# A change to a kernel

A Trainium2 kernel in Tile. Each change is traced through the code before it is run; then its result is given, and at the end why.

## The inputs

From the reference program:

~~~python
D_MODEL = 1024
BATCH = 1
SEQ = 512
DEPTH = 2
CTX_LEN = 256
GRID_W = 64
HEAD_DIM = 64
D_MIX = D_MODEL
N_GROUPS = 4
GROUP_W = D_MIX // N_GROUPS
EPS = 1e-6
ROPE_BASE = 10000.0
SWA_HEADS = GROUP_W // HEAD_DIM
SWA_KV_HEADS = SWA_HEADS // 2
SWA_WINDOW = 128
SWA_BLOCK = 128
SWA_Q = SWA_HEADS * HEAD_DIM
SWA_KV = SWA_KV_HEADS * HEAD_DIM
SWA_COLS = SWA_Q + 2 * SWA_KV
RET_HEADS = GROUP_W // HEAD_DIM
RET_W = RET_HEADS * HEAD_DIM
RET_CHUNK = 128
RET_EPS = 1e-5
RET_COLS = 4 * RET_W
RWKV_HEADS = GROUP_W // HEAD_DIM
RWKV_W = RWKV_HEADS * HEAD_DIM
RWKV_DECAY_LORA = 64
RWKV_A_LORA = 64
RWKV_GATE_LORA = 128
RWKV_EPS = 64e-5
RWKV_COLS = 3 * RWKV_W + RWKV_DECAY_LORA + RWKV_A_LORA + RWKV_GATE_LORA
MLA_HEADS = GROUP_W // HEAD_DIM
MLA_Q_LORA = 256
MLA_KV_LORA = 128
MLA_NOPE = 64
MLA_ROPE = 32
MLA_V = HEAD_DIM
MLA_QK = MLA_NOPE + MLA_ROPE
MLA_BLOCK = 128
MLA_COLS = MLA_Q_LORA + MLA_KV_LORA + MLA_ROPE
N_IN = SWA_COLS + RET_COLS + RWKV_COLS + MLA_COLS
~~~

The reference program's inputs, by name, type and shape:

~~~text
x: float32 [1, 512, 1024]
c: float32 [1, 1024]
ctx: float32 [1, 256, 1024]
c_ctx: float32 [1024]
ada_w: float32 [2, 1024, 6144]
ada_b: float32 [2, 6144]
pre_mix_g: float32 [2, 1024]
post_mix_g: float32 [2, 1024]
pre_mlp_g: float32 [2, 1024]
post_mlp_g: float32 [2, 1024]
w_in: float32 [2, 1024, 2976]
w_out: float32 [2, 1024, 1024]
swa_sink: float32 [2, 4]
ret_gn_g: float32 [2, 256]
rwkv_mu: float32 [2, 1024]
rwkv_w0: float32 [2, 2, 256]
rwkv_w_up: float32 [2, 2, 64, 256]
rwkv_a0: float32 [2, 2, 256]
rwkv_a_up: float32 [2, 2, 64, 256]
rwkv_g_up: float32 [2, 128, 256]
rwkv_kk: float32 [2, 256]
rwkv_ka: float32 [2, 256]
rwkv_rk: float32 [2, 4, 64]
rwkv_gn_g: float32 [2, 256]
mla_q_norm_g: float32 [2, 256]
mla_w_uq: float32 [2, 256, 384]
mla_kv_norm_g: float32 [2, 128]
mla_w_ukv: float32 [2, 128, 512]
mlp_w1: float32 [2, 1024, 4096]
mlp_w2: float32 [2, 4096, 1024]
~~~

## The kernel

This version passes the check below. Parts that the changes do not touch are left out, as marked.

~~~python
from contextlib import ExitStack
from itertools import chain
import numpy as np
import concourse.bass as bass
import concourse.tile as tile
from concourse import mybir
F32 = mybir.dt.float32
F32R = mybir.dt.float32r
BF16 = mybir.dt.bfloat16
AF = mybir.ActivationFunctionType
ALU = mybir.AluOpType
AX = mybir.AxisListType
PSUM = bass.MemoryType.PSUM
DRAM = bass.MemoryType.DRAM
DM = 1024
TC, TL, T = 256, 512, 768
# ... lines 17 to 23 left out
RW_R, RW_K, RW_V, RW_WD, RW_GD = 12, 14, 16, 18, 19
# ... lines 25 to 28 left out
def const_arrays():
    f = np.float32
    p = np.arange(128)
    same = (p[:, None] // 64) == (p[None, :] // 64)
# ... lines 33 to 46 left out
    L = 1
# ... lines 48 to 64 left out
    def rope(n_tok, d_rot):
# ... lines 66 to 70 left out
        ax, half, fr = d // d_ax, (d // (d_ax // 2)) % 2, d % (d_ax // 2)
# ... lines 72 to 74 left out
    cd, sd = rope(TL, 32)
# ... lines 76 to 91 left out
def merge(*streams):
    live = [[g, 0.0, float(tot)] for g, tot in streams]
    while live:
        z = min(live, key=lambda z: z[1] / z[2])
# ... lines 96 to 99 left out
def in_proportion(*streams):
    live = [[g, 0.0, float(tot)] for g, tot in streams]
    while live:
        z = min(live, key=lambda z: z[1] / z[2])
# ... lines 104 to 106 left out
            yield c
        except StopIteration:
            live.remove(z)
def run_all(g):
# ... lines 111 to 117 stand in the diff
        self.uid = 0
    def mm(self, ps, lhsT, rhs, start, stop):
        self.nc.tensor.matmul(ps, lhsT, rhs, start=start, stop=stop)
    def tp(self, ps, x, ident):
        self.nc.tensor.matmul(ps, x, ident, start=True, stop=True, is_transpose=True)
    def rebank(self, one, two):
        self.pairs, self.free_banks = one, {1: list(range(one)), 2: list(two)}
    def pr(self, n=512):
        b = self.free_banks[1].pop(0)
        return self.ps[:, 512 * b:512 * b + n]
# ... lines 128 to 132 left out
    def done(self, ps):
        b = ps.offset % 4096 // 512
        if b < self.pairs:
            self.free_banks[1].append(b)
        else:
# ... lines 138 to 143 stand in the diff
        return self.mp.tile([128, n], F32, tag="wr", name=name, bufs=2)
    def row(self, name):
        return self.D(name).rearrange("p h x -> p (h x)")[:, 0:1024]
    def cc(self, name, rows=slice(0, 128)):
        o, n = self.coff[name]
        return self.cst[rows, o:o + n]
    def split(self, hi, lo, src, lo_eng=None, pin=False):
        ins = self.nc.scalar.copy(hi, src)
# ... lines 152 to 157 left out
    def rsqrt_small(self, ss, n, eps):
        nc = self.nc
        k = ss.shape[1]
        r = self.mp.tile([128, k], F32, tag="rs", name="rs", bufs=4)
        nc.gpsimd.tensor_scalar(r, ss, 1.0 / n, eps, ALU.mult, ALU.add)
        nc.gpsimd.tensor_tensor(r, r, self.mhalf[:, 0:1].broadcast_to([128, k]), ALU.pow)
        return r
    def head_sums(self, squares, tiles, mul, add, add_op):
        nc, nb, nt = self.nc, len(squares), len(tiles)
        ps = self.pr(2 * nt * nb)
        p4 = ps.rearrange("p (q r t) -> p q r t", q=nb, r=2)
        for i, t in enumerate(tiles):
            for p in range(nb):
                self.mm(p4[:, p, :, i], squares[p][:, 128 * t:128 * t + 128], self.cc("sel2"), True, True)
# ... lines 172 to 181 left out
    def on_channels(self, col, n, tiles):
        ps = self.ptok()
        m = 128 // n
        for t in tiles:
            for j in range(n):
                self.mm(ps[m * j:m * j + m, 128 * t:128 * t + 128], col(j, t).broadcast_to([128, m]), self.cc("ident"), True, True)
        return ps
    def run(self):
        tc = self.tc
        with ExitStack() as es:
            en = es.enter_context
            self.cp = en(tc.tile_pool(name="const", bufs=1))
            self.mp = en(tc.tile_pool(name="main", bufs=1))
            self.ps = en(tc.tile_pool(name="psum", bufs=1, space=PSUM)).tile([128, 4096], F32, name="ps")
            self.rebank(4, (4, 6))
            self.dr = en(tc.tile_pool(name="dram", bufs=1, space=DRAM))
# ... lines 198 to 202 left out
                self.mlp(l, l == 0)
    def start(self):
        nc, I = self.nc, self.I
# ... lines 206 to 212 stand in the diff
        self.mhalf = self.cp.tile([128, 1], F32, name="mhalf")
        nc.vector.memset(self.mhalf, -0.5)
        self.ones32 = self.cp.tile([128, 32], F32, name="ones32")
        nc.vector.memset(self.ones32, 1.0)
        ps = self.pr(32)
        self.tp(ps, rows, self.cc("ident", slice(0, 32))[:, :32])
        th = self.cp.tile([128, 16], F32, name="cth")
        cs = self.cp.tile([128, 32], F32, name="ccs")
        nc.vector.tensor_copy(cs, ps)
        self.done(ps)
        nc.scalar.activation(th, cs[:, 0:16], AF.Tanh, scale=0.5)
        nc.vector.tensor_scalar(th, th, 0.5, 0.5, ALU.mult, ALU.add)
        self.sil = self.cp.tile([128, 8, 32], F32, name="sil")
        nc.vector.memset(self.sil, 0.0)
        nc.vector.tensor_tensor(self.sil[:, :, 0:2].rearrange("p k s -> p s k"), cs[:, 0:16].rearrange("p (s k) -> p s k", s=2),
                                th.rearrange("p (s k) -> p s k", s=2), ALU.mult)
        self.sel4 = self.cp.tile([128, 2], F32, name="sel4")
        nc.vector.tensor_reduce(self.sel4, self.cc("ident").rearrange("p (g s) -> p s g", s=32)[:, 0:2], axis=AX.X, op=ALU.add)
        self.mod = [self.dr.tile([2, 6 * DM], F32, name=f"mod{l}") for l in range(2)]
        self.xs = [self.dr.tile([T, DM], F32, name=f"xs{i}") for i in range(3)]
# ... lines 233 to 241 left out
        self.hT = [self.D("hT", F32R) for _ in range(8)]
        m = self.cp.tile([128, 32], F32, tag="modc", name="modc", bufs=1)
        A = self.cp.tile([128, 2, 8], F32, tag="modA", name="modA", bufs=1)
        m4 = m.rearrange("p (s w k) -> p s w k", s=2, w=2)
        b2 = cs[:, 16:32].rearrange("p (w k) -> p w k", w=2)
        ada = {}
        def load(k):
            ada[k] = [self.B("adaw") for _ in range(2)]
            for h in range(2):
                nc.sync.dma_start(ada[k][h], I["ada_s"][k][:, 1024 * h:1024 * h + 1024])
        def modulation(k):
            ps = self.pr(256)
# ... lines 254 to 260 stand in the diff
            for w in range(2):
                self.mm(ps[:, 2 * w:2 * w + 2], rows[:, 128 * w:128 * w + 128], self.sel4, True, True)
            nc.vector.tensor_tensor(m4[:, :, :, k].rearrange("p s w -> p w s"), ps.rearrange("p (w s) -> p w s", w=2),
                                    b2[:, :, k:k + 1].broadcast_to([128, 2, 2]), ALU.add)
# ... lines 265 to 277 left out
    def second_constants(self):
        nc, I = self.nc, self.I
        self.prm.append(self.params(1))
        self.msk = self.cp.tile([128, 3, 128], BF16, name="msk")
        nc.sync.dma_start(self.msk, I["c_mask"])
# ... lines 283 to 289 stand in the diff
        t = self.cp.tile([128, n], F32, name=f"prm{l}")
        nc.vector.tensor_copy(t, ps)
        self.done(ps)
        d, o = {}, 0
        for nm, c in PRM:
            d[nm] = t[:, o:o + c]
            o += c
        ex = self.cp.tile([128, 26], F32, name=f"prx{l}")
# ... lines 298 to 305 left out
        sk = self.cp.tile([128, 8], F32, name=f"sink{l}")
# ... lines 307 to 310 left out
    def ada(self, parts, n):
        nc, I = self.nc, self.I
        if n == 768:
            acc, ring = [[x[:, i] for i in range(2)] for x in (self.D("aacc"), self.D("aw"))]
        else:
            x = self.D("ada").rearrange("p h (q c) -> p (h q) c", c=n)
            acc, ring = [[x[:, i] for i in j] for j in ((0, 1), (2, 3))]
        at = [(l, c0, k) for l, c0 in parts for k in range(8)]
        def load(i):
            l, c0, k = at[i]
# ... lines 321 to 323 left out
        for i, (l, c0, k) in enumerate(at):
# ... lines 325 to 336 left out
            ps = self.pr(h)
            cuts = [(s, slice(64 * s + 32 * j, 64 * s + 32 * j + 32), h * j) for s in range(2) for j in range(2)]
            for s, r, c in cuts:
                self.mm(ps[r], self.ones32, acc[s][:, c:c + h], True, True)
                nc.sync.dma_start(bias[r], I["ada_b"][l, c0 + c:c0 + c + h].partition_broadcast(32))
# ... lines 342 to 344 left out
            for s, r, c in cuts:
                nc.sync.dma_start(self.mod[l][s:s + 1, c0 + c:c0 + c + h], bias[r.start:r.start + 1])
# ... lines 347 to 349 left out
    def modulation(self, l, gname, src):
        nc = self.nc
        m = self.cp.tile([128, 32], F32, tag="modc", name="modc", bufs=1)
        nc.vector.tensor_copy(m.rearrange("p (s g q) -> p s g q", s=2, g=4), src)
        A = self.cp.tile([128, 2, 8], F32, tag="modA", name="modA", bufs=1)
        m4 = m.rearrange("p (s w k) -> p s w k", s=2, w=2)
        for s in range(2):
            nc.vector.scalar_tensor_tensor(A[:, s], m4[:, s, 1], 1.0, self.prm[l][gname], ALU.add, ALU.mult)
        return A, m4
# ... lines 359 to 365 stand in the diff
        self.tp(ps, rows, self.cc("ident", slice(0, 32))[:, :32])
        mod = self.modulation(l, gname, ps.rearrange("p (s g q) -> p s g q", s=2, g=4))
        self.done(ps)
        return mod
    def x_norm(self, x, xhat, sq):
        nc = self.nc
        ss = self.mp.tile([128, 1], F32, tag="ss", name="ss", bufs=4)
# ... lines 373 to 375 left out
    def make_hT(self, hT, xh, mod, tl, room, blocks=range(8)):
# ... lines 377 to 379 left out
        cs = slice(t0, t0 + n)
        for k in blocks:
            ps = self.pr(n)
            for t in tl:
                self.tp(ps[:, 128 * t - t0:128 * t - t0 + 128], xh[t][:, 128 * k:128 * k + 128], self.cc("ident"))
# ... lines 385 to 388 left out
            hi, lo = hT[k][:, 0, cs], hT[k][:, 1, cs]
# ... lines 390 to 424 left out
    def mixers(self, l, emit):
# ... lines 426 to 428 left out
        for nm, n in (("swa", 4), ("mla", 3), ("ret", 8)):
            self.sp[nm] = self.dr.tile([n, 128, T], F32, name=f"sp_{nm}{l}")
# ... lines 431 to 438 left out
    def in_spilled(self, l, hT, emit):
# ... lines 440 to 506 left out
        yield from ahead("kpe", kpe())
        o = stage()
        nc.scalar.copy(o[0:32], ps[32:64])
# ... lines 510 to 512 left out
        for g in range(2):
            yield from block(SWA_Q + g, s["swa"][g], False, 0.125)
        yield from block(SWA_K, s["swa"][2], True, 1.0)
        yield from block(SWA_V, s["swa"][3], True, 1.0)
        for b in range(2):
            yield from block(RET_Q + b, s["ret"][b], False, 1.0)
            yield from block(RET_K + b, s["ret"][2 + b], True, 0.125)
            yield from block(RET_G + b, s["ret"][4 + b], False, 1.0)
            yield from block(RET_V + b, s["ret"][6 + b], True, 1.0)
    def attention(self, l, emit):
        merge((self.rw.tail(), 16.0), (self.mla_prep(l, emit), 14e3), (self.swa_prep(l, emit), 4e3))
        self.rebank(2, (2, 4, 6))
        rest = chain(self.rw.finish(), self.ret(l, emit), self.w_out(l, 0))
# ... lines 526 to 532 stand in the diff
        nm = mp.tile([128, 4], F32, tag="nm", name="nm", bufs=6)
        nc.vector.tensor_reduce(nm[:, 0:1], ps[:, :n], axis=AX.X, op=ALU.max, negate=True)
        if nsink is not None:
            nc.vector.tensor_tensor(nm[:, 0:1], nm[:, 0:1], nsink, ALU.min)
        else:
            nc.vector.tensor_tensor(nm[:, 0:1], nm[:, 0:1], scale, ALU.mult)
        p = self.B("prob")
        nc.scalar.activation(p[:, :n], ps[:, :n], AF.Exp, bias=nm[:, 0:1], scale=1.0 if scale is None else scale,
                             accum_out=nm[:, 1:2])
        self.done(ps)
        if nsink is not None:
            nc.scalar.activation(nm[:, 2:3], nm[:, 0:1], AF.Exp, bias=sink)
            nc.vector.tensor_tensor(nm[:, 1:2], nm[:, 1:2], nm[:, 2:3], ALU.add)
        nc.vector.reciprocal(nm[:, 3:4], nm[:, 1:2])
        nc.vector.tensor_scalar(p[:, :n], p[:, :n], nm[:, 3:4], None, ALU.mult)
        return p
    def transposed(self, p, n):
        pt = self.B("pt")
        nb = n // 128
        cuts = [0, nb] if nb <= 4 else [0, nb // 2, nb]
        for a, b in zip(cuts, cuts[1:]):
            ps = self.pr()
            for j in range(a, b):
                self.tp(ps[:, 128 * (j - a):128 * (j - a) + 128], p[:, 128 * j:128 * j + 128], self.cc("ident"))
            if a:
                self.nc.vector.tensor_copy(pt[:, 128 * a:128 * b], ps[:, :128 * (b - a)])
            else:
                self.nc.scalar.copy(pt[:, 128 * a:128 * b], ps[:, :128 * (b - a)])
# ... lines 561 to 590 left out
    def mla_prep(self, l, emit):
        nc, I = self.nc, self.I
# ... lines 593 to 595 left out
        qd, kw, ws, sq, rp, rt, mv = [self.D("mla") for _ in range(7)]
        kvd, wukv, wuq, sqk = kw[:, 0], kw[:, 1, 0:512], ws[:, 0].rearrange("p (k c) -> p k c", k=2), ws[:, 1]
        rk, tmp, kpe = rp[:, 0], rp[:, 1, 0:512], mv[:, 0]
        C, S = rt[:, 0, 0:512], rt[:, 1, 0:512]
# ... lines 600 to 645 left out
        half = [slice(0, 64), slice(64, 128)]
# ... lines 647 to 680 left out
    def mla(self, l, emit):
# ... lines 682 to 689 left out
        def values(key, pts, nk):
# ... lines 691 to 694 left out
            po = self.pr(128)
# ... lines 696 to 703 left out
    def swa_prep(self, l, emit):
        nc, I, s = self.nc, self.I, self.sp
# ... lines 706 to 714 left out
        C, S = rt[:, 0, 0:512], rt[:, 1, 0:512]
# ... lines 716 to 720 left out
        half = [slice(0, 64), slice(64, 128)]
# ... lines 722 to 741 left out
    def swa(self, l, emit):
        d = self.prm[l]
        qs, kh, kl, v = self.swt
        blocks = lambda t: [0, 1] + ([b for b in (t - 1, t, t + 1) if 2 <= b < 6] if t >= 2 else [])
        def scores(key, j):
# ... lines 747 to 756 left out
            if t >= 2:
                products(ps[:, 256:n], slice(128 * kb[2], 128 * kb[-1] + 128), False)
                ms = [(i, 1 if b == t - 1 else 2) for i, b in enumerate(kb) if b >= 2 and b != t]
# ... lines 760 to 763 left out
        def values(key, pts, n):
# ... lines 765 to 769 left out
            po = self.pr(128)
# ... lines 771 to 777 left out
    def ret(self, l, emit):
        nc, I = self.nc, self.I
        d, s = self.prm[l], self.sp
        c0 = 0 if emit else 2
# ... lines 782 to 786 left out
        for hp in range(2):
            qk, qd, gv = [self.D("ret") for _ in range(3)]
# ... lines 789 to 815 left out
            pu = self.pb()[:, 0:T]
# ... lines 817 to 820 left out
            S, U = cjx(self.B("rS")[:, 0:T]), cjx(pu)
# ... lines 822 to 831 left out
            for j in range(2):
                r = slice(64 * j, 64 * j + 64)
                ps = self.ptok()
                for c in range(c0, 6):
                    cs = slice(128 * c, 128 * c + 128)
# ... lines 837 to 845 left out
            po = self.ptok()
            for c in range(c0, 6):
                cs = slice(128 * c, 128 * c + 128)
# ... lines 849 to 872 left out
    def closing(self, l, which, src, dst, mod, hT, room):
# ... lines 874 to 896 left out
        def step(t, y=None, add=None, free=False):
# ... lines 898 to 934 left out
    def out(self, l, emit):
        nc = self.nc
        tiles = [2, 3, 4, 5] + ([0, 1] if emit else [])
# ... lines 938 to 941 left out
        def half(t, nh):
            if t not in yp:
                yp[t] = self.pb()
            ps = yp[t][:, 512 * nh:512 * nh + 512]
            ts_ = slice(128 * t, 128 * t + 128)
            for j, key in enumerate(self.ORDER):
                y, w = self.y[key], self.wo[nh, j]
                self.mm(ps, y[:, 0, ts_], w[:, 0], j == 0, False)
                self.mm(ps, y[:, 0, ts_], w[:, 1], False, False)
                self.mm(ps, y[:, 1, ts_], w[:, 0], False, j == 7)
        tile_of = lambda d: lambda t: d[128 * t:128 * t + 128]
        step = self.closing(l, (2048, "post_mix_g"), lambda t: self.x_src(l, t), tile_of(self.xs[2 * l]), mod, self.hT,
# ... lines 954 to 962 left out
    def mlp(self, l, emit):
        nc, I = self.nc, self.I
        tiles = [2, 3, 4, 5] + ([0, 1] if emit else [])
# ... lines 966 to 1010 left out
        def down(sc, f, wd, after=None):
            for t in tiles:
# ... lines 1013 to 1017 left out
                for nh, b in order:
                    cs = slice(512 * nh, 512 * nh + 512)
# ... lines 1020 to 1060 left out
        for i, _ in enumerate(body()):
# ... lines 1062 to 1067 left out
class Rwkv:
    def __init__(self, K, l, emit):
        self.K, self.l, self.emit = K, l, emit
        self.nc, self.mp, self.d = K.nc, K.mp, K.prm[l]
    def project(self, hT):
        K, nc, mp, d = self.K, self.nc, self.mp, self.d
        I, l = K.I, self.l
# ... lines 1075 to 1080 left out
        self.wa, self.wa2 = wa[:, 0], wa[:, 1]
        v = K.D("rwv")
        a0 = 0 if self.emit else 256
        blocks = [(2, RW_K, True, "k"), (3, RW_K + 1, True, "k"), (6, RW_WD, True, "wa"), (0, RW_R, False, "r"),
# ... lines 1085 to 1120 left out
        K.late = None
        norm = None
        for i, (b, c0, full, nm) in enumerate(blocks):
# ... lines 1124 to 1166 left out
            if nm == "v":
                nc.sync.dma_start(self.dv[b % 2][:, a0:], dst[:, a0:])
            if (nm, b) == ("k", 3):
                norm = self.normalise()
                next(norm)
            if (nm, b) == ("k", 2):
# ... lines 1173 to 1176 left out
        self.vt = K.D("rwvt").rearrange("p a (b q x) -> p (a b) q x", q=2, x=64)
        for c in range(0, 12, 4):
            pv = K.pr(512).rearrange("p (c q x) -> p c q x", c=4, q=2)
            for j in range(4):
                for p in range(2):
                    for par in range(2):
                        rr = slice(64 * par, 64 * par + 64)
                        K.mm(pv[rr, j, p, :], v[rr, p, 64 * (c + j):64 * (c + j) + 64], K.cc("cent", rr)[:, rr], True, True)
            nc.scalar.copy(self.vt[:, c:c + 4], pv)
            K.done(pv)
    def tables(self):
        K, nc, mp = self.K, self.nc, self.mp
        I, l = K.I, self.l
        two = lambda nm: [x[:, 512 * i:512 * i + 512] for x in [K.B(nm)] for i in range(2)]
        self.wup, self.w0 = two("wup")
        nc.sync.dma_start(self.wup[0:64].rearrange("p (d c) -> p d c", d=2), I["rwkv_w_up"][l].rearrange("d p c -> p d c"))
        nc.sync.dma_start(self.wup[64:128].rearrange("p (d c) -> p d c", d=2), I["rwkv_a_up"][l].rearrange("d p c -> p d c"))
# ... lines 1194 to 1209 stand in the diff
        self.ta, self.kt = two("tak")
# ... lines 1211 to 1219 stand in the diff
        for p in range(2):
            nc.vector.tensor_scalar(self.kh[:, p], self.k[:, p], d["rwkv_kk"][:, p:p + 1], None, ALU.mult)
            nc.scalar.activation(sq[:, p], self.kh[:, p], AF.Square)
        yield
        r = K.head_sums([sq[:, 0], sq[:, 1]], list(range(6)), 1.0, 1e-12, ALU.max)
# ... lines 1225 to 1231 stand in the diff
        nc.sync.dma_start(dd.rearrange("q r (t x) -> (q r t) x", x=128), rr)
        for p in range(2):
            for j in range(2):
                nc.sync.dma_start(sq[64 * j:64 * j + 64, p], dd[p, j].partition_broadcast(64))
        for p in range(2):
            nc.vector.tensor_tensor(self.kh[:, p], self.kh[:, p], sq[:, p], ALU.mult)
    def iclr(self, tiles, ta):
        K, nc = self.K, self.nc
        ps = K.pr(512).rearrange("p (d q x) -> p d q x", d=2, q=2)
        ta = ta.rearrange("p (d q x) -> p d q x", d=2, q=2)
        for dr in range(2):
# ... lines 1243 to 1248 left out
    def bonus(self, t):
        K, nc, d = self.K, self.nc, self.d
        ts_ = slice(128 * t, 128 * t + 128)
        bo = self.bo.rearrange("p (d q x) -> p d q x", d=2, q=2)
        for dr in range(2):
            nc.sync.dma_start(bo[:, dr], self.dkt[dr][:, :, ts_])
        yield 0.1
        tf = bo[:, 0]
        nc.vector.tensor_tensor(tf, tf, bo[:, 1], ALU.add)
        ps = K.pr(256)
        for p in range(2):
            nc.vector.scalar_tensor_tensor(tf[:, p], tf[:, p], d["rwkv_rk"][:, p:p + 1], self.r[:, p, ts_], ALU.mult, ALU.mult)
            K.mm(ps[:, 128 * p:128 * p + 128], K.cc("ones64"), tf[:, p], True, True)
        nc.scalar.copy(bo[:, 1], ps.rearrange("p (q x) -> p q x", q=2))
        K.done(ps)
        nc.sync.dma_start(self.ds[:, :, ts_].rearrange("q p x -> p q x"), bo[:, 1])
        yield 1
    def front(self, u, tiles, un):
        K, nc, mp, d = self.K, self.nc, self.mp, self.d
        has_r = self.emit or u >= 2
        tsl = [slice(128 * t, 128 * t + 128) for t in tiles]
        ps = K.pr(512)
        for dr in range(2):
            K.mm(ps[:, 256 * dr:256 * dr + 256], self.wa[0:64, tsl[dr]], self.wup[0:64, 256 * dr:256 * dr + 256], True, True)
        lw = self.lw
        nc.vector.tensor_tensor(lw, ps, self.w0, ALU.add)
        K.done(ps)
        nc.scalar.activation(lw, lw, AF.Tanh, scale=0.5)
        nc.gpsimd.tensor_scalar(lw, lw, -0.5 * C_DEC, -0.5 * C_DEC, ALU.mult, ALU.add)
        ps = K.pr(512)
        for dr in range(2):
            for p in range(2):
                o = 256 * dr + 128 * p
                K.mm(ps[:, o:o + 128], lw[:, o:o + 128], K.cc("trif" if dr == 0 else "trib"), True, True)
        E = self.E.rearrange("p d q c x -> p (d q c) x")
        nc.scalar.activation(E[:, :, 1:65], ps.rearrange("p (z x) -> p z x", x=64), AF.Exp)
        Ei = self.Ei.rearrange("p (z x) -> p z x", x=64)
        nc.scalar.activation(Ei, ps.rearrange("p (z x) -> p z x", x=64), AF.Exp, scale=-1.0)
        K.done(ps)
        wc = mp.tile([128, 2, 2, 2, 1], F32, tag="wc", name="wc", bufs=3)
        nc.gpsimd.tensor_scalar(wc[:, 0], self.E[:, 0, :, :, 64:65], 1.0, None, ALU.mult)
        nc.gpsimd.tensor_scalar(wc[:, 1], self.E[:, 1, :, :, 1:2], 1.0, None, ALU.mult)
        yield 1.5
        ta = self.iclr(tiles, self.ta)
        ch = lambda x, dr: x[:, :, tsl[dr]].rearrange("p q (c x) -> p q c x", c=2)
        KR = K.B("KR").rearrange("p (d q c w x) -> p d q c w x", d=2, q=2, c=2, w=2)
        for dr in range(2):
            o = 0 if dr == 0 else 2
            nc.vector.tensor_tensor(KR[:, dr, :, :, 0], self.E[:, dr, :, :, o:o + 64], ch(self.kh, dr), ALU.mult)
            if has_r:
                nc.vector.tensor_tensor(KR[:, dr, :, :, 1], self.E[:, dr, :, :, 1:65], ch(self.r, dr), ALU.mult)
            else:
                nc.gpsimd.memset(KR[:, dr, :, :, 1], 0.0)
        yield 1.5
        BK = K.B("BK").rearrange("p (d q c w x) -> p d q c w x", d=2, q=2, c=2, w=2)
# ... lines 1304 to 1306 left out
        for dr in range(2):
# ... lines 1308 to 1310 left out
        bk = BK.rearrange("p d q c w x -> p (d q c) w x")
        fl = lambda x: x.rearrange("p d q (c x) -> p (d q c) x", c=2)
        for par in range(2):
            rr = slice(64 * par, 64 * par + 64)
            (nc.gpsimd if par else nc.vector).tensor_tensor(bk[rr, :, par], fl(kt)[rr], Ei[rr], ALU.mult)
# ... lines 1316 to 1343 stand in the diff
        for par in range(2):
            rr = slice(64 * par, 64 * par + 64)
            pt = K.pr(512).rearrange("p (d z x) -> p d z x", d=2, x=64)
            for dr in range(2):
                for c in range(2):
                    for p in range(2):
                        K.tp(pt[:, dr, 2 * c + p], BK[rr, dr, p, c].rearrange("p a x -> p (a x)"), K.cc("ident", rr)[:, rr])
# ... lines 1351 to 1398 stand in the diff
        for z in range(4):
# ... lines 1400 to 1410 stand in the diff
        xn = un["xn"] = self.xn[u % 2]
        for dr in range(2):
# ... lines 1413 to 1419 stand in the diff
    def steps(self, u, tiles, un):
        K, nc, mp = self.K, self.nc, self.mp
        G, KR, Tt, xn, wc = un["G"], un["KR"], un["T"], un["xn"], un["wc"]
        emit = self.emit or u >= 2
        hv = [slice(0, 64), slice(64, 128)]
        dps = [(dr, p) for dr in range(2) for p in range(2)]
        v4 = lambda a: a.rearrange("p (d q x) -> p d q x", d=2, q=2)
        P1, S = self.P1, self.S
        for step in range(2):
            cs = [step, 1 - step]
# ... lines 1430 to 1443 stand in the diff
            nc.scalar.copy(P1[hv[1], 1], p1[hv[1]])
            for dr in range(2):
                for par in range(2):
                    K.mm(pu[hv[1 - par], dr], xn[:, dr, cs[dr], 1 - par], P1[:, :, dr, par], True, True)
            nc.vector.tensor_copy(T3[hv[0], 1], pu[hv[0]])
            nc.scalar.copy(T3[hv[1], 0], pu[hv[1]])
            K.done(bank)
            yield 2
            bank = K.pr()
            pn, po = v4(bank[:, 0:256]), v4(bank[:, 256:512])
            last = u == 5 and step == 1
            if not last:
                for dr, p in dps:
                    for par, r in enumerate(hv):
                        K.mm(pn[r, dr, p], Tt[:, par, dr, 2 * cs[dr] + p], T3[:, par, dr, p], True, True)
            if emit:
                for dr, p in dps:
                    c = cs[dr]
                    if S is not None:
# ... lines 1463 to 1476 stand in the diff
                if S is None:
                    for par, r in enumerate(hv):
                        nc.gpsimd.tensor_scalar(Sn[r, par], tmp[r], 1.0, None, ALU.mult)
                else:
                    for par, r in enumerate(hv):
                        for dr in range(2):
                            nc.gpsimd.tensor_tensor(Sn[r, par, dr], S[r, par, dr], wb(r, dr), ALU.mult)
                        nc.vector.tensor_tensor(Sn[r, par], Sn[r, par], tmp[r], ALU.add)
                S = Sn
            K.done(bank)
            yield 2
        self.S = S
    def recur(self):
        orders = [[0, 1, 2, 3, 4, 5], [1, 0, 5, 4, 3, 2]]
        self.tiles = tiles = [(orders[0][u], orders[1][u]) for u in range(6)]
        self.un = un = [{} for _ in range(6)]
        self.S = None
        done = {4: [3, 4], 5: [2, 5]}
        if self.emit:
# ... lines 1496 to 1502 stand in the diff
            if u < 5:
                work.append((self.front(u + 1, tiles[u + 1], un[u + 1]), 6.3))
            yield from in_proportion(*work)
            for t in done.get(u, []):
                yield from self.bonus(t)
    def tail(self):
        yield from self.steps(5, self.tiles[5], self.un[5])
    def finish(self):
        K, nc, d = self.K, self.nc, self.d
        tq0 = 0 if self.emit else 256
        segs = [LAT, CTX] if self.emit else [LAT]
        sx = K.D("fin")
# ... lines 1515 to 1517 left out
        for p in range(2):
            (of, ob), (bo, bs) = ([x[:, 0], x[:, 1]] for x in [K.D("fin") for _ in range(2)])
            nc.sync.dma_start(of[:, tq0:], self.do[0][:, p, tq0:])
            nc.sync.dma_start(ob[:, tq0:], self.do[1][:, p, tq0:])
            nc.sync.dma_start(bo[:, tq0:], self.dv[p][:, tq0:])
            nc.sync.dma_start(bs[:, tq0:], self.ds[p][:, tq0:])
            nc.gpsimd.tensor_tensor(bo[:, tq0:], bo[:, tq0:], bs[:, tq0:], ALU.mult)
            nc.vector.tensor_tensor(of[:, tq0:], of[:, tq0:], ob[:, tq0:], ALU.add)
            sq = K.B("fsq")
            nc.scalar.activation(sq[:, tq0:T], of[:, tq0:], AF.Square)
            yield 500
            rs = yield from K.head_rstd(sq, list(range(tq0 // 128, 6)), 1.0 / 64, 64e-5, ALU.add)
# ... lines 1530 to 1544 left out
def lay_out(inputs):
# ... lines 1546 to 1561 left out
    rows = np.concatenate([(perm[128 * b:128 * b + 128] if m == "swa" else np.arange(128 * b, 128 * b + 128)) + base[m]
# ... lines 1563 to 1574 left out
    I = {}
    for name, a in arrays.items():
        I[name] = nc.dram_tensor(f"in_{name}_dram", a.shape, mybir.dt.from_np(a.dtype), kind="ExternalInput").ap()
# ... lines 1578 to 1582 left out
~~~

## The check

Each version is built for the chip and then run in the instruction-level simulator with its race detector on. The run must end, and the outputs must be finite and agree with the reference within bounds. A version can fail by a data race, a semaphore race, a deadlock, NaN or inf, wrong values, a read of memory that it has not written, or a refusal by the build. The simulator fills memory that was never written with NaN and refuses most reads of bytes that still belong to an earlier tile. Tile gives a tile its slot at its first write; tiles of one tag take their slots in the order in which the code first writes them, while other ready work may be reordered; a deadlock over slots is found when the kernel is built.

## Change 1, to the kernel above

~~~diff
--- before.py
+++ after.py
@@ -111,7 +111,7 @@
     for _ in g:
         pass
 class Block:
-    ND, NB = 17, 16
+    ND, NB = 15, 16
     def __init__(self, tc, I, O, coff, dbg=None):
         self.tc, self.nc, self.I, self.O, self.coff = tc, tc.nc, I, O, coff
         self.flip = 0
@@ -138,6 +138,8 @@
             self.free_banks[2].append(b - b % 2)
     def D(self, name, dt=F32):
         return self.mp.tile([128, 2, T], dt, tag="D", name=name, bufs=self.ND)
+    def G(self, name, dt=F32):
+        return self.mp.tile([128, 2, 33, 32], dt, tag="G", name=name, bufs=2)
     def B(self, name, dt=F32):
         return self.mp.tile([128, 1024], dt, tag="B", name=name, bufs=self.NB)
     def W(self, name, n=1024):
@@ -206,7 +208,7 @@
         self.rebank(2, (2, 4, 6))
         self.cst = self.cp.tile([128, I["c_cst"].shape[1]], F32, name="cst")
         nc.sync.dma_start(self.cst[:, 0:128], I["c_cst"][:, 0:128])
-        rows = self.cp.tile([32, 128], F32, tag="rows", name="crows", bufs=2)
+        rows = self.cp.tile([32, 128], F32, tag="rows", name="crows", bufs=1)
         nc.sync.dma_start(rows[0:8], I["c"].rearrange("o (k p) -> (o k) p", p=128))
         nc.sync.dma_start(rows[8:16], I["c_ctx"].rearrange("(k p) -> k p", p=128))
         nc.sync.dma_start(rows[16:32], I["ada_b"][0, 0:2048].rearrange("(k p) -> k p", p=128))
@@ -254,7 +256,7 @@
             for r in range(8):
                 g = r % 4
                 self.mm(ps[32 * g:32 * g + 32], self.sil[:, r, :], ada[k][r // 4][:, 256 * g:256 * g + 256], r < 4, r >= 4)
-            rows = self.mp.tile([128, 256], F32, tag="arow", name="arow", bufs=1)
+            rows = self.mp.tile([128, 256], F32, tag="ot", name="arow", bufs=1)
             nc.vector.tensor_copy(rows, ps)
             self.done(ps)
             ps = self.pr(4)
@@ -283,7 +285,7 @@
     def params(self, l):
         nc, I = self.nc, self.I
         n = sum(c for _, c in PRM)
-        rows = self.cp.tile([n, 128], F32, tag="rows", name="prow", bufs=2)
+        rows = self.cp.tile([n, 128], F32, tag="rows", name="prow", bufs=1)
         nc.sync.dma_start(rows, I["prm"][l])
         ps = self.pr(n)
         self.tp(ps, rows, self.cc("ident", slice(0, n))[:, :n])
@@ -359,7 +361,7 @@
     def mod_channels(self, l, which):
         nc = self.nc
         off, gname = ((0, "pre_mix_g") if which == 0 else (3072, "pre_mlp_g"))
-        rows = self.cp.tile([32, 128], F32, tag="rows", name="mrows", bufs=2)
+        rows = self.cp.tile([32, 128], F32, tag="rows", name="mrows", bufs=1)
         for s in range(2):
             nc.sync.dma_start(rows[16 * s:16 * s + 16], self.mod[l][s, off:off + 2048].rearrange("(j p) -> j p", p=128))
         ps = self.pr(32)
@@ -526,7 +528,10 @@
         streams = [(self.mla(l, emit), 58000.0 * (1.0 if emit else 0.84)), (self.swa(l, emit), 54000.0 * (1.0 if emit else 0.84)), (rest, 44000.0 * (1.0 if emit else 0.84))]
         merge(*streams)
     def ypair(self, key):
-        self.y[key] = self.D("y", F32R)
+        if key[0] == "rwkv":
+            self.y[key] = self.G("y", F32R).rearrange("p d b x -> p (d b x)")[:, 0:2 * T].rearrange("p (h x) -> p h x", h=2)
+        else:
+            self.y[key] = self.D("y", F32R)
         return self.y[key][:, 0], self.y[key][:, 1]
     def softmax(self, ps, n, nsink, sink, scale):
         nc, mp = self.nc, self.mp
@@ -1194,16 +1199,17 @@
         nc.sync.dma_start(self.w0, I["rwkv_w0"][l].rearrange("d c -> (d c)").partition_broadcast(128))
         self.E = mp.tile([128, 2, 2, 2, 66], F32, tag="E", name="E", bufs=1)
         nc.gpsimd.memset(self.E, 1.0)
-        self.Mp = K.D("Mp").rearrange("p a x -> p (a x)")[:, 0:1152].rearrange("p (z b x) -> p z b x", b=4, x=32)
-        self.Xp = K.B("Xp").rearrange("p (z b x) -> p z b x", z=8, b=4)
-        self.X, self.Xt, self.Y, self.Mo = [x.rearrange("p (z x) -> p z x", x=32) for x4 in [K.B("XY")]
+        self.X, self.Xt, self.Y, self.Yt = [x.rearrange("p (z x) -> p z x", x=32) for x4 in [K.B("XY")]
                                             for x in [x4[:, 256 * i:256 * i + 256] for i in range(4)]]
+        self.GM = [K.G("GM") for _ in range(2)]
+        for x in self.GM:
+            nc.gpsimd.tensor_scalar(x[:, :, 32], K.cc("id32").unsqueeze(1).broadcast_to([128, 2, 32]), 1.0, None, ALU.mult)
         half = lambda x: x.rearrange("p (i d q x) -> p i d q x", i=2, d=2, q=2)
         self.Sd = [half(x) for x in two("Sd")]
         P1, self.bo = two("P1")
         self.P1 = half(P1)
         self.xn, self.T3 = [[half(x) for x in two(nm)] for nm in ("xn", "T3")]
-        self.lw = self.wa2[:, 0:512]
+        self.lw, self.sn = self.wa2[:, 0:512], self.wa2[:, 512:768]
         Y32, self.Ei = two("YE")
         self.Y32 = Y32.rearrange("p (z x) -> p z x", x=64)
         nc.vector.tensor_scalar(self.Y32, K.cc("id64").unsqueeze(1).broadcast_to([128, 8, 64]), -1.0, None, ALU.mult)
@@ -1211,9 +1217,6 @@
         for x in (self.P1, *self.Sd):
             for i in range(2):
                 nc.gpsimd.memset(x[64 - 64 * i:128 - 64 * i, i], 0.0)
-        for x in (self.Mp[:, 0:8], self.Xp):
-            nc.gpsimd.memset(x, 0.0)
-        nc.gpsimd.tensor_scalar(self.Mp[:, 8], K.cc("ident").rearrange("p (b x) -> p b x", b=4), 1.0, None, ALU.mult)
     def normalise(self):
         K, nc, d = self.K, self.nc, self.d
         sq = K.D("ksq")
@@ -1225,7 +1228,7 @@
         yield
         pt = K.pr(128)
         K.tp(pt[0:24], r, K.cc("ident"))
-        rr = self.mp.tile([24, 128], F32, tag="hrr", name="hrr", bufs=1)
+        rr = self.mp.tile([24, 128], F32, tag="ot", name="hrr", bufs=1)
         nc.vector.tensor_copy(rr, pt[0:24])
         K.done(pt)
         dd = K.dr.tile([2, 2, T], F32, name=f"rstd{self.l}")
@@ -1316,28 +1319,20 @@
             nc.vector.scalar_tensor_tensor(bk[rr, :, 1 - par], fl(ta)[rr], 0.5, Ei[rr], ALU.mult, ALU.mult)
         yield 1.5
         un.update(KR=KR, BK=BK, wc=wc)
-    def gram(self, un):
+    def gram(self, u, un):
         K, nc = self.K, self.nc
         KR, BK = un["KR"], un["BK"]
-        G = K.D("G").rearrange("p d (w z x) -> p d w z x", w=3, z=4)
+        G = self.GM[u % 2]
         for dr in range(2):
-            gm = K.cc("gmf" if dr == 0 else "gmb")
-            ms = lambda rows, c0: gm[rows, c0:c0 + 64].unsqueeze(1).broadcast_to([rows.stop - rows.start, 4, 64])
+            gm = K.cc("gmf" if dr == 0 else "gmb").unsqueeze(1).broadcast_to([128, 4, 128])
             for par in range(2):
-                rr, rm = slice(64 * par, 64 * par + 64), slice(64 - 64 * par, 128 - 64 * par)
+                rr = slice(64 * par, 64 * par + 64)
                 pg = K.pr(512).rearrange("p (z x) -> p z x", x=128)
                 for c in range(2):
                     for p in range(2):
                         K.mm(pg[:, 2 * c + p], BK[rr, dr, p, c].rearrange("p a x -> p (a x)"),
                              KR[rr, dr, p, c].rearrange("p a x -> p (a x)"), True, True)
-                for a in range(2):
-                    b = 2 * (1 - par) + a
-                    rb, z = slice(32 * b, 32 * b + 32), slice(4 * dr, 4 * dr + 4)
-                    nc.vector.tensor_tensor(self.Mp[rb, z, b], pg[rb, :, 32 * a:32 * a + 32], ms(rb, 0)[:, :, 32 * a:32 * a + 32], ALU.mult)
-                    if a == dr:
-                        nc.scalar.copy(self.Mo[rb, z], pg[rb, :, 32 - 32 * a:64 - 32 * a])
-                nc.vector.tensor_tensor(G[:, dr, par], pg[:, :, 64:128], ms(slice(0, 128), 64), ALU.mult)
-                nc.vector.tensor_tensor(G[rr, dr, 2], pg[rr, :, 0:64], ms(rr, 0), ALU.mult)
+                nc.vector.tensor_tensor(G[:, dr, 16 * par:16 * par + 16].rearrange("p (z b) x -> p z (b x)", z=4), pg, gm, ALU.mult)
                 K.done(pg)
             yield 3
         Tt = K.B("T").rearrange("p (a d z x) -> p a d z x", a=2, d=2, z=4)
@@ -1351,48 +1346,54 @@
             nc.scalar.copy(Tt[:, par], pt)
             K.done(pt)
             yield 3
-        un.update(G=G, T=Tt)
+        un.update(G=G[:, :, 0:32].rearrange("p d (a z w b) x -> p d a z w (b x)", a=2, z=4, w=2), T=Tt)
     def inverse(self, u, un):
         K, nc = self.K, self.nc
-        Mp, Mo, Xp, X, Xt, Y = self.Mp, self.Mo, self.Xp, self.X, self.Xt, self.Y
+        GM, BK, KR = self.GM[u % 2], un["BK"], un["KR"]
+        X, Xt, Y, Yt = self.X, self.Xt, self.Y, self.Yt
         flat = lambda x: x.rearrange("p z x -> p (z x)")
         hv = [slice(0, 64), slice(64, 128)]
-        dd = [slice(0, 4), slice(4, 8)]
         qd = [slice(32 * b, 32 * b + 32) for b in range(4)]
         dz = lambda x: x.rearrange("p (d z) x -> p d z x", d=2)
-        lm = lambda L, r=slice(0, 128): (K.cc(f"lm{L}", r).rearrange("p (d x) -> p d x", d=2).unsqueeze(2)
-                                         .broadcast_to([r.stop - r.start, 2, 4, 32]))
-        for b, r in enumerate(qd):
-            nc.vector.tensor_tensor(dz(Y[r]), dz(Mp[r, 0:8, b]), lm(1, r), ALU.mult)
+        lm = lambda L, dr: K.cc(f"lm{L}")[:, 32 * dr:32 * dr + 32].unsqueeze(1).broadcast_to([128, 4, 32])
+        halves = [(dr, slice(4 * dr, 4 * dr + 4)) for dr in range(2)]
+        blocks = [(b, 1 - b // 2, b % 2) for b in range(4)]
+        pi = K.pr(256).rearrange("p (z x) -> p z x", x=32)
+        for dr, zz in halves:
+            for c in range(2):
+                for p in range(2):
+                    for b, par, a in blocks:
+                        rr = slice(64 * par, 64 * par + 64)
+                        K.mm(pi[qd[b], 4 * dr + 2 * c + p], BK[rr, dr, p, c].rearrange("p a x -> p (a x)")[:, 32 * b:32 * b + 32],
+                             KR[rr, dr, p, c, 0, 32 * a:32 * a + 32], True, True)
+            nc.vector.tensor_tensor(Y[:, zz], pi[:, zz], lm(1, dr), ALU.mult)
+        K.done(pi)
         nc.vector.tensor_tensor(Y, K.cc("id32").unsqueeze(1).broadcast_to([128, 8, 32]), Y, ALU.subtract)
         nc.vector.transpose(flat(X), flat(Y))
         yield 1
         L = 2
-        lmd = lambda L, dr: K.cc(f"lm{L}")[:, 32 * dr:32 * dr + 32].unsqueeze(1).broadcast_to([128, 4, 32])
         while L < 32:
-            pa = K.pr(512).rearrange("p (d w b x) -> p d w b x", d=2, w=2, b=4)
-            for dr, zz in enumerate(dd):
+            pa = K.pr(512).rearrange("p (z w x) -> p z w x", w=2, x=32)
+            for dr, zz in halves:
                 for z in range(zz.start, zz.stop):
-                    K.mm(pa[qd[z % 4], dr].rearrange("p w b x -> p w (b x)"), X[:, z],
-                         Mp[:, z:9:8 - z].rearrange("p w b x -> p w (b x)"), True, True)
-                nc.vector.tensor_tensor(Y[:, zz], pa[:, dr, 0], lmd(L, dr), ALU.mult)
-                nc.scalar.copy(Xt[:, zz], pa[:, dr, 1])
-                for b, r in enumerate(qd):
-                    nc.vector.transpose(Xp[r, zz, b], Y[r, zz])
-                pass
+                    for b, par, a in blocks:
+                        m = 16 * par + 4 * (z % 4) + a
+                        K.mm(pa[qd[b], z], X[qd[b], z], GM[qd[b], dr, m:33:32 - m], True, True)
+                nc.vector.tensor_tensor(Y[:, zz], pa[:, zz, 0], lm(L, dr), ALU.mult)
+                nc.scalar.copy(Xt[:, zz], pa[:, zz, 1])
+                nc.vector.transpose(flat(Yt[:, zz]), flat(Y[:, zz]))
             K.done(pa)
             yield 1
             pz = K.pr(256).rearrange("p (z x) -> p z x", x=32)
-            for dr, zz in enumerate(dd):
+            for dr, zz in halves:
                 for z in range(zz.start, zz.stop):
-                    K.mm(pz[qd[z % 4], zz], Xt[:, z], Xp[:, z].rearrange("p b x -> p (b x)"), True, True)
+                    for b, par, a in blocks:
+                        K.mm(pz[qd[b], z], Xt[qd[b], z], Yt[qd[b], z], True, True)
                 nc.vector.tensor_tensor(X[:, zz], X[:, zz], pz[:, zz], ALU.subtract)
-                pass
             K.done(pz)
             yield 1
             L *= 2
-        for b, r in enumerate(qd):
-            nc.vector.transpose(Xp[r, :, b], X[r])
+        nc.vector.transpose(flat(Xt), flat(X))
         Y = self.Y32
         py = K.pr(256).rearrange("p (z x) -> p z x", x=32)
         lo, hi = slice(0, 32), slice(32, 64)
@@ -1400,11 +1401,11 @@
             for dr, (a, b) in enumerate(((hi, lo), (lo, hi))):
                 for i in range(2):
                     r = slice(64 * i + b.start, 64 * i + b.stop)
-                    K.mm(py[64 * i + a.start:64 * i + a.stop, 4 * dr + z], Mo[r, 4 * dr + z], X[r, 4 * dr + z], True, True)
+                    K.mm(py[64 * i + a.start:64 * i + a.stop, 4 * dr + z], GM[r, dr, 16 * (1 - i) + 4 * z + 1 - dr], X[r, 4 * dr + z], True, True)
         for dr, (a, b) in enumerate(((hi, lo), (lo, hi))):
             for i in range(2):
                 r = slice(64 * i + a.start, 64 * i + a.stop)
-                nc.vector.tensor_copy(Y[r, dd[dr], b], py[r, dd[dr]])
+                nc.scalar.copy(Y[r, halves[dr][1], b], py[r, halves[dr][1]])
         K.done(py)
         yield 1
         pz = K.pr(512).rearrange("p (d c q x) -> p d c q x", d=2, c=2, q=2)
@@ -1413,7 +1414,9 @@
             for c in range(2):
                 for p in range(2):
                     z = 4 * dr + 2 * c + p
-                    K.mm(pz[hv[p], dr, c].rearrange("p q x -> p (q x)"), Y[:, z], Xp[:, z].rearrange("p b x -> p (b x)"), True, True)
+                    out = pz[hv[p], dr, c].rearrange("p q x -> p (q x)")
+                    for b in range(4):
+                        K.mm(out[:, 32 * b:32 * b + 32], Y[qd[b], z], Xt[qd[b], z], True, True)
             nc.scalar.copy(xn[:, dr], pz[:, dr])
             yield 1
         K.done(pz)
@@ -1430,14 +1433,14 @@
             gc = [2 * tiles[dr] + cs[dr] for dr in range(2)]
             T3 = self.T3[step]
             for par, r in enumerate(hv):
-                nc.gpsimd.memset(T3[hv[1 - par], par], 0.0)
                 for dr in range(2):
                     nc.gpsimd.tensor_scalar(T3[r, par, dr], self.vt[r, gc[dr]], 1.0, None, ALU.mult)
             bank = K.pr()
             p1, pu = v4(bank[:, 0:256]), v4(bank[:, 256:512])
             for p in range(2):
                 for dr in range(2):
-                    K.mm(p1[hv[p], dr], G[:, dr, 2, 2 * cs[dr] + p], T3[:, :, dr, p], True, S is None)
+                    for par, r in enumerate(hv):
+                        K.mm(p1[hv[p], dr, par], G[r, dr, par, 2 * cs[dr] + p, 0], T3[r, par, dr, p], True, S is None)
                     if S is not None:
                         K.mm(p1[hv[p], dr], KR[:, dr, p, cs[dr], 0], S[:, :, dr, p], False, True)
             nc.vector.tensor_copy(P1[hv[0], 0], p1[hv[0]])
@@ -1463,14 +1466,14 @@
                         for par, r in enumerate(hv):
                             K.mm(po[r, dr, p], S[:, par, dr, p], KR[:, dr, p, c, 1], True, False)
                     for par, r in enumerate(hv):
-                        K.mm(po[r, dr, p], T3[:, par, dr, p], G[:, dr, par, 2 * c + p], S is None, True)
+                        K.mm(po[r, dr, p], T3[:, par, dr, p], G[:, dr, par, 2 * c + p, 1], S is None, True)
                 ot = mp.tile([128, 2, 2, 64], F32, tag="ot", name="ot", bufs=1)
                 nc.scalar.copy(ot, po)
                 for dr in range(2):
                     nc.sync.dma_start(self.do[dr][:, :, 64 * gc[dr]:64 * gc[dr] + 64], ot[:, dr])
             if not last:
                 wb = lambda r, dr: wc[r, dr, :, cs[dr], :].broadcast_to([r.stop - r.start, 2, 64])
-                tmp = mp.tile([128, 2, 2, 64], F32, tag="sn", name="sn", bufs=1)
+                tmp = v4(self.sn)
                 for dr in range(2):
                     nc.vector.tensor_tensor(tmp[:, dr], pn[:, dr], wb(slice(0, 128), dr), ALU.mult)
                 Sn = self.Sd[step]
@@ -1496,7 +1499,7 @@
             done[1], done[2] = [0], [1]
         yield from self.front(0, tiles[0], un[0])
         for u in range(6):
-            yield from self.gram(un[u])
+            yield from self.gram(u, un[u])
             work = [(self.inverse(u, un[u]), 11.0)]
             if u > 0:
                 work.append((self.steps(u - 1, tiles[u - 1], un[u - 1]), 16))
~~~

### Trace

**Step 1. The hunks.**
- `ND` 17 → 15: tag "D" loses two slots of 2·768·4 = 6144 B.
- New `G()`: tag "G", [128,2,33,32] fp32, 8448 B, bufs 2.
- `crows`, `prow`, `mrows`: tag "rows", bufs 2 → 1.
- `arow` and `hrr` move to tag "ot" (bufs 1).
- `ypair`: the rwkv `y` tiles move from "D" to "G".
- `tables`: `Mp`, `Xp`, `Mo` and their memsets go. `Yt`, `GM[0..1]` (identity in block 32) and `sn` in `wa2[:, 512:768]` arrive.
- `gram`: one multiply writes blocks 16·par..16·par+15 of `GM[u % 2]`.
- `inverse`: new PSUM group `pi`. `pa`, `pz` and the last `pz` become 32-row matmuls. The `py` operand changes and its copy moves to ScalarE.
- `steps`: the T3 memset is removed, `p1` is split by `par`, `G` is re-indexed, `tmp` is `self.sn`.
- `recur`: passes `u`.

**Step 2. Space.** Removed: 12288 (D), 512 (rows), 1024 (arow), 512 (hrr), 1024 (sn), together 15360 B. Added: 16896 B. The net growth is 1536 B per partition. The full total cannot be formed from the printed lines.

**Step 3. Slots.** Can a tag run dry at build time?
- "rows": each tile is loaded, read once by `self.tp` and is then dead, so one slot cycles.
- "ot": `arow` (1024 B) dies after its two matmuls, `hrr` dies after its DMA to `dd`, and `ot` is 1024 B. The lifetimes follow one another.
- "D": during `recur`, `Mp` and two live `G` tiles leave, three against the two slots removed. In attention the two rwkv `y` tiles leave. The peaks of the other phases lie in lines left out.
- "G": the `y` tiles come after `tail()`, the last reader of `GM[1]`, since `finish` runs in the second merge. The next layer's `GM` is first written in `tables` and needs the earlier `y` released; its readers stand earlier in program order.

No cycle shows in the printed lines.

**Step 4. `GM` contents.** `pg[:, z]` has 128 columns: 0:64 from `KR` w=0 and 64:128 from w=1. The write `G[:, dr, 16*par:16*par+16]` as "(z b) x" puts column block b of z at index 16·par + 4z + b. The view "(a z w b)" gives 16a + 4z + 2w + b, which agrees. All 128 partitions of blocks 0..31 are written, and block 32 is written in `tables`. `gram(u)` writes `GM[u % 2]` while `steps(u-1)` reads the other tile, and `steps(u-2)` precedes it in program order. Every read of `GM` has a writer.

**Step 5. The group `pi`.** `blocks` = (0,1,0), (1,1,1), (2,0,0), (3,0,1). For dr=c=p=0:
- b=0: operands on partitions 64..127, output partitions 0..31, columns 0:32.
- b=1: operands 64..127, output 32..63.
- b=2 and b=3: operands 0..63, outputs 64..95 and 96..127.

Two row tiles write one bank. Do they meet in a quadrant? Each quadrant b always has the same `par`, on every trip up to z=7, so each quadrant is written from one row tile only. The quadrant clash is absent here, though the bank is shared.

**Step 6. `pa` and the first `pz`.** The slice `m:33:32 - m` takes blocks m and 32. For b=0, z=0: m=16, step 16, indices 16 and 32. For b=2, z=0: m=0, step 32. For b=1, z=7: m=16+12+1=29, step 3, indices 29 and 32. The output `pa[qd[b], z]` is [32,2,32], matching 64 moving columns. Operands start at 32b and the output starts at 32b, so row tile b writes only quadrant b, as with `py`. `Yt[:, zz]` is written by the transpose before `pz` reads it. These close on the quadrant index.

**Step 7. The last `pz` in `inverse`.**
`out = pz[hv[p], dr, c]...` and `K.mm(out[:, 32*b:32*b+32], Y[qd[b], z], Xt[qd[b], z], True, True)` for b in 0..3.
- First trip (dr=c=p=0): the output is partitions 0..63, quadrants 0 and 1 of one bank. b=0 has operands on partitions 0..31 and columns 0:32. b=1 has operands on 32..63 and columns 32:64. b=2 has 64..95 and columns 64:96. b=3 has 96..127 and columns 96:128.
- Middle trip (dr=0, c=1, p=1): partitions 64..127, columns 128:256, again four row tiles.
- Last trip (dr=1, c=1, p=1): columns 384:512, the same pattern.

Four consecutive matmuls from four different 32-row tiles write the same bank and the same quadrants, 32 fp32 columns each. Does anything separate them? They write disjoint columns and share no data, all four operand pairs are ready once `Xt` and `Y` are written, and no instruction or wait stands between them. The Trainium skill, "PSUM — Partial Sum Buffer", states that different row tiles must not access one bank at once, that software has to synchronise them, and that such writes into one bank and quadrant raise the collision error at four or more columns. The Trainium skill, "TensorE: Matmul & The Clock Gate", states that matmuls on distinct row groups run concurrently, starting a few nanoseconds apart, so program order does not part them. All of PSUM is the single tile `ps`, so no separate tile per row group exists. The replaced line was one 128-row matmul against the zero-padded `Xp`. This is an unordered bank conflict on every schedule, first met in `inverse(0)` of layer 0.

**Step 8. `p1` in `steps`.** `K.mm(p1[hv[p], dr, par], G[r, ...], T3[r, par, dr, p], True, S is None)`: par=0 uses rows 0..63 and par=1 rows 64..127, both into partitions `hv[p]` of one bank, back to back. This is a second row-tile conflict. The second `start=True` also clears the written-bits of par=0's columns. When `S` exists, the `KR`·`S` matmul with start False would on a chip then overwrite par=0's partial sum and add only on par=1's, which gives wrong values there. This first happens at step 1 of `steps(0)`, which runs after `inverse(0)`.

**Step 9. The removed T3 memset.** `pn` and `po` read `T3[:, par, dr, p]` on all 128 partitions. `T3[r, par]` comes from `vt`, and `T3[hv[0], 1]` and `T3[hv[1], 0]` are written from `pu` before those reads. `p1` now reads only `T3[r, par]`. Nothing unwritten is read.

**Step 10. The rest.** `sn` takes `wa2[:, 512:768]`, disjoint from `lw` at 0:512, and is written on all partitions before the add. The ScalarE copy from `py` reads PSUM and writes SBUF on matching partitions, which is legal. The `y` view takes 1536 of 2112 columns. The `py` operand index 16(1−i)+4z+1−dr stays within 0..29.

**Step 11. Weighing.** A build refusal for 1536 B of growth, or a slot deadlock on "D", is possible but not shown by the printed lines. The row-tile sharing in `pi` and `pa` stays on separate quadrants. The last `pz` of `inverse` conflicts in bank and quadrant on every schedule, and it precedes both faults of step 8. The forecast is a failure by PSUM bank conflict in `inverse`.

Verdict before the run: it fails with a data race (chance of passing: 4 in 100).

### Result

The version failed with a data race.

~~~text
PsumBankConflict: PSUM bank conflict (core 0): PE WRITE(ps_64) and the earlier PE WRITE(ps_64) both use PSUM bank 2, partitions 0-31, and nothing orders them: the earlier instruction is PE instruction #1049 and engine PE is only synchronized with PE instructions through #1047. PSUM collision: two Tensor Engine matmuls from different row tiles (stationary operands at SBUF partitions 0 and 32, tiling mode 32x64) write the same PSUM bank quadrant (partitions 0-63 and 0-63) without ordering. The PE array runs different row tiles of one tiling mode concurrently; on trn2 this is NRT error 1004 (PSUM_COLLISION) at 4 or more fp32 columns per matmul and silently wrong sums at 1-2 columns.
Prior Instruction I-1696 :  PE Matmult wait:S[DVE_49]>=188 out=[dt.float32@ps_64_set+1024:[[4096, 64], [1, 32]]] in=[dt.float32@XY_552_set+256:[[1024, 32], [1, 32]], dt.float32@YE_561_set:[[1024, 32], [1, 64]]] start_tensor_calc=True stop_tensor_calc=True tile_size=(32, 64) tile_position=(0, 0) 
Current Instruction I-1697 :  PE Matmult wait:S[Activation_49]>=81 out=[dt.float32@ps_64_set+1056:[[4096, 64], [1, 32]]] in=[dt.float32@XY_552_set+33024:[[1024, 32], [1, 32]], dt.float32@YE_561_set+32768:[[1024, 32], [1, 64]]] start_tensor_calc=True stop_tensor_calc=True tile_size=(32, 64) tile_position=(32, 0) 
~~~

## Trying a fix

Step 7 found this fault. I-1696 and I-1697 are b=0 and b=1: XY_552+256 is Xt, YE_561 is Y, positions (0, 0) and (32, 0), columns 0:32 and 32:64 of bank 2. A repair needs a cross-engine dependency between row tiles. Step 8's conflict and cleared written-bits are mended too.

~~~diff
--- before.py
+++ after.py
@@ -1411,13 +1411,14 @@
         pz = K.pr(512).rearrange("p (d c q x) -> p d c q x", d=2, c=2, q=2)
         xn = un["xn"] = self.xn[u % 2]
-        for dr in range(2):
-            for c in range(2):
-                for p in range(2):
-                    z = 4 * dr + 2 * c + p
-                    out = pz[hv[p], dr, c].rearrange("p q x -> p (q x)")
-                    for b in range(4):
-                        K.mm(out[:, 32 * b:32 * b + 32], Y[qd[b], z], Xt[qd[b], z], True, True)
-            nc.scalar.copy(xn[:, dr], pz[:, dr])
-            yield 1
+        for b in range(4):
+            q, cx = b // 2, slice(32 * (b % 2), 32 * (b % 2) + 32)
+            for dr in range(2):
+                for c in range(2):
+                    for p in range(2):
+                        z = 4 * dr + 2 * c + p
+                        K.mm(pz[hv[p], dr, c, q, cx], Y[qd[b], z], Xt[qd[b], z], True, True)
+            nc.scalar.copy(xn[:, :, :, q, cx], pz[:, :, :, q, cx])
+            if b % 2:
+                yield 1
         K.done(pz)
     def steps(self, u, tiles, un):
@@ -1434,4 +1435,5 @@
             T3 = self.T3[step]
             for par, r in enumerate(hv):
+                nc.gpsimd.memset(T3[hv[1 - par], par], 0.0)
                 for dr in range(2):
                     nc.gpsimd.tensor_scalar(T3[r, par, dr], self.vt[r, gc[dr]], 1.0, None, ALU.mult)
@@ -1441,7 +1443,7 @@
                 for dr in range(2):
                     for par, r in enumerate(hv):
-                        K.mm(p1[hv[p], dr, par], G[r, dr, par, 2 * cs[dr] + p, 0], T3[r, par, dr, p], True, S is None)
-                    if S is not None:
-                        K.mm(p1[hv[p], dr], KR[:, dr, p, cs[dr], 0], S[:, :, dr, p], False, True)
+                        K.mm(p1[hv[p], dr, par], G[:, dr, par, 2 * cs[dr] + p, 0], T3[:, par, dr, p], True, S is None)
+                        if S is not None:
+                            K.mm(p1[hv[p], dr, par], KR[:, dr, p, cs[dr], 0], S[:, par, dr, p], False, True)
             nc.vector.tensor_copy(P1[hv[0], 0], p1[hv[0]])
             nc.scalar.copy(P1[hv[1], 1], p1[hv[1]])
~~~

Each row tile now fills its columns for all eight z, and the ScalarE copy of them stands before the next tile's writes to that bank, so they are ordered. For `p1`, zeroed T3 halves let 128-row operands drop the other head's rows, and each start is followed by its own accumulation. No tile, bank or yield total is added. The main risks are that the copy's bank dependency is not drawn, or wrong values elsewhere in the change. Chance of passing: 85 in 100.

The patched version passed the check.

The run confirms that the patched version is ordered and agrees with the reference; it was not run on a chip. It cures the fault, giving up overlap between the four row tiles, the 64-row `p1` pieces and the dropped memset. "needs a cross-engine dependency" is too strict: separate banks would also do. "the other head's rows" is false: they are the same head's, from BK's other half. The `p1` hunks had no run alone.

## Why change 1 failed

The rule, from the message and the Trainium skill, "PSUM — Partial Sum Buffer": different row tiles of one tiling mode must not write one bank and quadrant unordered. The passing kernel issued one 128-row matmul against the zero-padded `Xp`, so no second row tile existed. The zeroed halves of `T3` did the same for `p1`.

A chip can meet this fault: where the two writes overlap, at 32 columns each, both sources give error 1004.

The trace in hindsight. Step 7 decided it; its first trip is the reported pair.

Step 7, "no instruction or wait stands between them": I-1697 carries `wait:S[Activation_49]>=81`, likely for the copy from `py` into `Y` rows 32..63. It does not order the two matmuls.

Step 6, "row tile b writes only quadrant b, as with `py`": in `py`, operands on 0..31 write 32..63 (dr=0) and the reverse (dr=1). Each quadrant still has one row tile.

Steps 2 and 3 rested on left-out lines. The kernel built and ran, which settles the 1536 B growth and the "D" slots. The faults of step 8 were never met by a run: the first run stopped before them, and the patched version no longer has them.

To carry over. When a zero-padded 128-row matmul is split into 32- or 64-row matmuls, list operand start partition, PSUM bank and output quadrants for each piece. Two operand starts of one tiling mode landing in one bank and quadrant collide even on disjoint columns, unless a wait covers the earlier matmul or an explicit drain stands between.
